# A change to a kernel

A Trainium2 kernel in Tile. Each change is traced through the code before it is run; then its result is given, and at the end why.

## The inputs

From the reference program:

~~~python
D_MODEL = 1024
BATCH = 1
SEQ = 256
DEPTH = 1
MEM_LEN = 256
CHUNK = 64
ML_HEADS = 4
ML_DV = D_MODEL // ML_HEADS
ML_DQK = ML_DV // 2
ML_QK_W = ML_HEADS * ML_DQK
ML_V_W = ML_HEADS * ML_DV
GDN_DK = 128
GDN_DV = 128
GDN_QK_HEADS = D_MODEL // GDN_DK
GDN_V_HEADS = 2 * GDN_QK_HEADS
GDN_QK_W = GDN_QK_HEADS * GDN_DK
GDN_V_W = GDN_V_HEADS * GDN_DV
GDN_CONV_CH = 2 * GDN_QK_W + GDN_V_W
CONV_K = 4
XA_HEADS = 4
XA_DH = D_MODEL // XA_HEADS
N_EXPERTS = 32
TOP_K = 4
D_EXPERT = D_MODEL
SWIGLU_LIMIT = 7.0
SWIGLU_ALPHA = 1.702
MOE_BLOCK = 256
DN_ALPHA = (2 * DEPTH) ** 0.25
DN_BETA = (8 * DEPTH) ** -0.25
LN_EPS = 1e-5
RMS_EPS = 1e-6
IN_SPLITS = (ML_QK_W, ML_QK_W, ML_V_W, ML_V_W, 2 * ML_HEADS,
             GDN_CONV_CH, GDN_V_W, GDN_V_HEADS, GDN_V_HEADS, D_MODEL, D_MODEL)
IN_W = sum(IN_SPLITS)
kernel_name = 'hybrid_mlstm_gdn_xattn_moe_deepnorm'
~~~

The reference program's inputs, by name, type and shape:

~~~text
x: float32 [1, 256, 1024]
mem: float32 [1, 256, 1024]
ln_in_g: float32 [1024]
ln_in_b: float32 [1024]
w_in: float32 [1, 1024, 11304]
ml_gate_bias: float32 [1, 8]
ml_norm_g: float32 [1, 1024]
gdn_conv_w: float32 [1, 4, 4096]
gdn_a_log: float32 [1, 16]
gdn_dt_bias: float32 [1, 16]
gdn_norm_g: float32 [1, 128]
w_branch_ml: float32 [1, 1024, 1024]
w_branch_gdn: float32 [1, 2048, 1024]
w_mix_out: float32 [1, 1024, 1024]
ln1_g: float32 [1, 1024]
ln1_b: float32 [1, 1024]
xa_wq: float32 [1, 1024, 1024]
xa_wk: float32 [1, 1024, 1024]
xa_wv: float32 [1, 1024, 1024]
xa_wo: float32 [1, 1024, 1024]
ln2_g: float32 [1, 1024]
ln2_b: float32 [1, 1024]
w_router: float32 [1, 1024, 32]
b_router: float32 [1, 32]
w_gu: float32 [1, 32, 1024, 2048]
b_gu: float32 [1, 32, 2048]
w_dn: float32 [1, 32, 1024, 1024]
b_dn: float32 [1, 32, 1024]
ln3_g: float32 [1, 1024]
ln3_b: float32 [1, 1024]
~~~

## The kernel

This version passes the check below. Parts that the changes do not touch are left out, as marked.

~~~python
from contextlib import ExitStack
import concourse.bass as bass
import concourse.tile as tile
from concourse import mybir
from concourse._compat import with_exitstack
F32 = mybir.dt.float32
F32R = mybir.dt.float32r
BF16 = mybir.dt.bfloat16
I32 = mybir.dt.int32
U32 = mybir.dt.uint32
AF = mybir.ActivationFunctionType
OP = mybir.AluOpType
AX = mybir.AxisListType
PSUM = bass.MemoryType.PSUM
DRAM = bass.MemoryType.DRAM
S = 256
D = 1024
KT = 8
CH = 64
NCH = S // CH
HQ = 8
HV = 16
MH = 4
NE = 32
CAP = 64
ALPHA = 2.0 ** 0.25
NEG = -1.0e30
RING = 21
ORD = "qqqkqkkkvvvvvvvvmmmmmmmm"
JY = 2
FILL = ["", "", "g", "", "u", ""]
IY = 4
R1 = 7
GB = 2
GR = 0
GK = 1
KD = (1, 0, 1, 0, 1, 1, 0, 1)
KS = 10
DS = 6
LN1Y = 2
GM_PRE = 3
R0 = 2
LY = 3
LY0 = 2
LY1 = 1
RY = [1, 0, 1, 1, 1, 2]
LK = 2
MQ0, MK0, MV0, MO0, MIF0 = 0, 512, 1024, 2048, 3072
CV0, GZ0, GA0, GM0, GG0 = 3080, 7176, 9224, 9256, 10280
class Block:
    def __init__(self, w2d, r0, c0, x, tm=False, first=True, last=True, evac=None, before=None, after=None):
        self.w2d, self.r0, self.c0, self.x, self.tm = w2d, r0, c0, x, tm
        self.first, self.last, self.evac, self.before, self.after = first, last, evac, before, after
        self.ps, self.half_evac = None, None
@with_exitstack
def tile_layer(ctx: ExitStack, tc: tile.TileContext, A, out, stop=None):
# ... lines 57 to 61 left out
    const = ctx.enter_context(tc.tile_pool(name="const", bufs=1))
    keep = ctx.enter_context(tc.tile_pool(name="keep", bufs=1))
    dram = ctx.enter_context(tc.tile_pool(name="dram", bufs=1, space=DRAM))
    pctx = ctx.enter_context(ExitStack())
    psum = pctx.enter_context(tc.tile_pool(name="psum", bufs=1, space=PSUM))
    sm = ctx.enter_context(tc.tile_pool(name="small", bufs=2))
    rctx = ctx.enter_context(ExitStack())
    wpool = rctx.enter_context(tc.tile_pool(name="wpool", bufs=1, side="right"))
    act1 = rctx.enter_context(tc.tile_pool(name="act1", bufs=6, side="right"))
    tctx = ctx.enter_context(ExitStack())
    TMP = [tctx.enter_context(tc.tile_pool(name="tmp", bufs=9, side="right"))]
    lctx = ctx.enter_context(ExitStack())
    act2 = lctx.enter_context(tc.tile_pool(name="act2", bufs=9))
    mk_pool = lctx.enter_context(tc.tile_pool(name="mix_small", bufs=1))
    def ps_proj(name):
        return psum.tile([128, 512], F32, name=name, tag="pp", bufs=3)
    def ps_misc(name):
        return psum.tile([128, 512], F32, name=name, tag="pt", bufs=5)
    def a1(shape, dt, name):
        return act1.tile(shape, dt, name=name, tag="a1")
    def a2(shape, dt, name):
        return act2.tile(shape, dt, name=name, tag="a2")
    def t2(shape, name, dt=F32):
        return TMP[-1].tile(shape, dt, name=name, tag="t2")
    def bcast_row(dst, ap1d):
        nc.gpsimd.dma_start(dst, bass.AP(tensor=ap1d.tensor, offset=ap1d.offset, ap=[[0, 128], [1, D]]))
    def dump(t):
        nc.sync.dma_start(out[0].rearrange("(t p) d -> p t d", p=128), t)
    blocks = []
    sides = []
    def load(b, by_cols=False):
        b.raw = wpool.tile([128, KT, 256], F32, name="w_raw", tag="w_raw", bufs=2)
        b.hi, b.lo = [], []
        for c in range(2 if by_cols else 0):
            cs = slice(c * 128, (c + 1) * 128)
            nc.sync.dma_start(b.raw[:, :, cs],
                              b.w2d[b.r0:b.r0 + D, b.c0 + c * 128:b.c0 + (c + 1) * 128].rearrange("(k p) c -> p k c", p=128))
        for kh in range(0 if by_cols else 2):
            r0 = b.r0 + kh * 512
            nc.sync.dma_start(b.raw[:, 4 * kh:4 * kh + 4],
                              b.w2d[r0:r0 + 512, b.c0:b.c0 + 256].rearrange("(k p) c -> p k c", p=128))
    def split_part(b, c):
        if b.tm:
            shape, raw = [128, 4, 256], b.raw[:, 4 * c:4 * c + 4]
        else:
            shape, raw = [128, KT, 128], b.raw[:, :, c * 128:(c + 1) * 128]
        sp = wpool.tile([128, 2] + shape[1:], F32R, name="w_sp", tag="w_sp", bufs=4)
        hi, lo = sp[:, 0], sp[:, 1]
        nc.scalar.copy(hi, raw)
        nc.vector.tensor_sub(lo, raw, hi)
        b.hi.append(hi)
        b.lo.append(lo)
    def half(b, c, ks=None):
        xh, xl = b.x
        if b.ps is None:
# ... lines 117 to 134 left out
    def step_sides():
        for g in list(sides):
            try:
                next(g)
            except StopIteration:
                sides.remove(g)
    def drain(g):
        if g in sides:
            for _ in g:
                pass
            sides.remove(g)
    def spawn(g):
        sides.append(g)
        try:
            next(g)
        except StopIteration:
            sides.remove(g)
        return g
    def run_blocks(seq, ahead=()):
        full = list(seq) + list(ahead)
        def get(i):
            return full[i] if i < len(full) else None
# ... lines 157 to 183 left out
    def evac_now(gen):
        for _ in gen:
            pass
    ident = const.tile([128, 128], F32, name="ident")
    imj = mk_pool.tile([128, 128], F32, name="imj")
    nc.gpsimd.iota(imj, pattern=[[1, 128]], base=0, channel_multiplier=-1, allow_small_or_imprecise_dtypes=True)
    nc.vector.tensor_scalar(ident, imj, 0.0, None, op0=OP.is_equal)
    ones = const.tile([128, 128], F32, name="ones")
    nc.vector.memset(ones, 1.0)
    eps_ln = const.tile([128, 1], F32, name="eps_ln")
    nc.vector.memset(eps_ln, 1e-5)
    tri = const.tile([128, 128], BF16, name="tri")
    nc.gpsimd.tensor_scalar(tri, imj, 0.0, None, op0=OP.is_gt)
    ones_b = const.tile([128, 128], BF16, name="ones_b")
    nc.gpsimd.memset(ones_b, 1.0)
    eps_rms = const.tile([128, 1], F32, name="eps_rms")
# ... lines 200 to 204 left out
    hres = keep.tile([128, 2, D], F32, name="hres")
    def affine_col(dst, src, g, b, on_act):
        if on_act:
            nc.scalar.activation(dst, src, AF.Identity, bias=b, scale=g)
        else:
            nc.vector.tensor_scalar(dst, src, g, b, op0=OP.mult, op1=OP.add)
# ... lines 211 to 226 left out
    def gen_affine(gb, g, b, n):
        bcast_row(gb[:, 0], g)
        bcast_row(gb[:, 1], b)
        for _ in range(n):
            yield
        for t in range(2):
            yield
            nc.vector.tensor_mul(hres[:, t], hres[:, t], gb[:, 0])
            yield
            nc.vector.tensor_add(hres[:, t], hres[:, t], gb[:, 1])
    def small_params():
        P = {}
        P["gb_r"] = t2([16, 128], "gb_r")
        for i, nm in enumerate(("ln_in_g", "ln_in_b")):
            nc.gpsimd.dma_start(P["gb_r"][8 * i:8 * i + 8], A[nm].rearrange("(k p) -> k p", p=128))
        rb = P["rb"] = mk_pool.tile([128, 2], F32, name="rb")
        nc.gpsimd.memset(rb, 0.0)
        def col(dst, ap, off, n, step):
            nc.gpsimd.dma_start(dst, bass.AP(tensor=ap.tensor, offset=ap.offset + off, ap=[[step, n], [1, 1]]))
        col(rb[0:4, 0:1], A["ml_gate_bias"], 0, 4, 1)
# ... lines 247 to 250 left out
        P["smif"] = mk_pool.tile([128, KT, 8], F32, name="smif")
        P["sgab"] = mk_pool.tile([128, KT, 32], F32, name="sgab")
# ... lines 253 to 260 left out
    P = small_params()
# ... lines 262 to 265 left out
    mask128 = mk_pool.tile([128, 128], F32, name="mask128")
    nc.vector.tensor_scalar(mask128, imj, 0.0, NEG, op0=OP.is_lt, op1=OP.mult)
    mask_t = mk_pool.tile([128, CH], F32, name="mask_t")
    mask_n = mk_pool.tile([128, CH], F32, name="mask_n")
# ... lines 270 to 273 left out
    sel_m = mk_pool.tile([MH, MH, 128], F32, name="sel_m")
    nc.vector.tensor_copy(sel_m, ident[:MH, :MH][:, :, None].to_broadcast([MH, MH, 128]))
    sel_p = a2([16, HQ, 2, 64], F32, "sel_p")
    r16 = mk_pool.tile([16, 2, HQ], F32, name="r16")
    nc.vector.tensor_copy(r16, ident[:16, :16].rearrange("r (p h) -> r p h", p=2))
    nc.vector.tensor_copy(sel_p, r16.rearrange("r p h -> r h p")[:, :, :, None].to_broadcast([16, HQ, 2, 64]))
    rst = mk_pool.tile([96, 2, 3, HQ], F32, name="rst")
# ... lines 281 to 283 left out
    sgn = mk_pool.tile([128, 1], F32, name="sgn")
# ... lines 285 to 297 left out
    kT_d = dram.tile([128, KT * S], F32, name="kT_d")
    memT_d = dram.tile([2, 128, KT * S], F32R, name="memT_d")
    C = {}
    def gen_ln_in():
        st = sm.tile([128, 2, 2, 6], F32, name="ln_st0")
        mv = sm.tile([128, 2, 4], F32, name="ln_mv0")
        for _ in range(LY0):
# ... lines 305 to 311 left out
        for _ in range(LY1):
# ... lines 313 to 315 left out
        pg = ps_misc("ps_gbin")
        nc.tensor.transpose(pg[:, :16], P["gb_r"], ident[:16, :16])
        gbc = mk_pool.tile([128, 16], F32, name="gbc_in")
        nc.vector.tensor_copy(gbc, pg[:, :16])
        for _ in range(LY):
            yield
        for i, _ in enumerate(transpose_split(hres, hT_hi, hT_lo, gbc)):
            if i % LK == LK - 1:
                yield
    def ev_xk(u):
        def f(ps):
            nc.scalar.copy(kT_sp[:, 2 * u:2 * u + 2], ps)
            if u == 3:
                for i, m in enumerate((memT_hi, memT_lo)):
                    nc.gpsimd.dma_start(memT_d[i], m.rearrange("p k t -> p (k t)"))
                nc.gpsimd.dma_start(kT_d, kT_sp.rearrange("p k t -> p (k t)"))
            return
            yield
        return f
    def gen_rows0():
        fac = C["fac"] = mk_pool.tile([128, 1], F32, name="fac")
# ... lines 337 to 343 left out
        cw = C["cw"] = mk_pool.tile([128, 4, 32], F32, name="cw")
        nc.vector.tensor_copy(cw, pv[:, 0:128].rearrange("p (j t) -> p j t", j=4))
        ng = C["ng"] = mk_pool.tile([128, 9], F32, name="ng")
# ... lines 347 to 349 left out
    def gen_rows():
# ... lines 351 to 356 left out
        stack = C["stack"] = mk_pool.tile([96, S], F32, name="stack")
        nc.vector.memset(stack, 0.0)
        L = slice(64, 112)
        R = a2([128, 8, S], F32, "row_tmp")
# ... lines 361 to 371 left out
        for _ in range(RY[0]):
# ... lines 373 to 376 left out
        for _ in range(RY[1]):
# ... lines 378 to 384 left out
        for _ in range(RY[2]):
# ... lines 386 to 390 left out
        for _ in range(RY[3]):
            yield
        gam = stack[0:16]
        pg = ps_misc("ps_gcol")[:, :NCH * 24].rearrange("p (c q h) -> p c q h", c=NCH, q=3)
# ... lines 395 to 398 left out
        gcol = C["gcol"] = mk_pool.tile([128, NCH, 3, HQ], F32, name="gcol")
        nc.vector.tensor_copy(gcol, pg)
        edec = C["edec"] = mk_pool.tile([128, NCH, HQ], F32, name="edec")
        nc.vector.tensor_sub(edec, gcol[:, :, 2], gcol[:, :, 0])
        nc.scalar.activation(edec, edec, AF.Exp)
        egam = C["egam"] = mk_pool.tile([128, NCH, HQ], F32, name="egam")
        nc.scalar.activation(egam, gcol[:, :, 0], AF.Exp)
        for _ in range(RY[4]):
# ... lines 407 to 410 left out
        mc = C["mc"] = mk_pool.tile([MH, S], F32, name="mc")
# ... lines 412 to 414 left out
        for _ in range(RY[5]):
# ... lines 416 to 425 left out
        egt = C["egt"] = mk_pool.tile([128, NCH, HV], F32, name="egt")
        nc.scalar.activation(egt, pe1, AF.Exp)
        mflo = C["mflo"] = mk_pool.tile([128, 2, MH], F32, name="mflo")
        nc.scalar.activation(mflo, pc[:, :, 1], AF.Exp, scale=-1.0)
        mcol = C["mcol"] = mk_pool.tile([128, 2, MH], F32, name="mcol")
# ... lines 431 to 455 left out
    ss = mk_pool.tile([128, NCH, 16], F32, name="ss")
    one_col = mk_pool.tile([128, 63], F32, name="one_col")
    nc.gpsimd.memset(one_col, 0.0)
    nc.gpsimd.memset(one_col[:, 31:32], 1.0)
    ss_sel = mk_pool.tile([64, 8, 2], F32, name="ss_sel")
# ... lines 461 to 464 left out
    b2 = mk_pool.tile([128, NCH, HQ], F32, name="b2")
    begam = mk_pool.tile([128, NCH, HQ], F32, name="begam")
    rbeta = mk_pool.tile([128, NCH, HQ], F32, name="rbeta")
    def conv_taps(ps, ch0):
        cw = C["cw"]
        y = t2([128, 2, S], "cv_y")
        for c in range(2):
            nc.scalar.activation(y[:, c], ps[:, c], AF.Copy, scale=cw[:, 3, ch0 + c:ch0 + c + 1])
        for j in range(1, 4):
            for c in range(2):
                nc.vector.scalar_tensor_tensor(y[:, c, j:], ps[:, c, :S - j], cw[:, 3 - j, ch0 + c:ch0 + c + 1],
                                               y[:, c, j:], op0=OP.mult, op1=OP.add)
        return y
# ... lines 478 to 525 left out
    def gen_kk():
        e_t, e_n, gcol = C["e_t"], C["e_n"], C["gcol"]
        yield
        t = sm.tile([128, NCH, HQ], F32, name="b2_t")
# ... lines 530 to 547 left out
    def gen_inv():
        a_n = C["e_n"]
        an2 = a_n.rearrange("p h c j -> p (h c) j")
        a_d = dram.tile([4, 32, 32, 32], F32, name="a_d")
# ... lines 552 to 561 left out
        for _ in range(4):
# ... lines 563 to 574 left out
        xt_d = dram.tile([4, 32, 32, 32], F32, name="xt_d")
        x_d = dram.tile([2, 32, 32, 32], F32, name="x_d")
# ... lines 577 to 587 left out
        for _ in range(IY):
# ... lines 589 to 627 left out
    oss = mk_pool.tile([128, NCH, HQ], F32, name="oss")
    def gen_scan():
# ... lines 630 to 633 left out
        for c in range(NCH):
            V = {}
            def key_state(g):
                gs = slice(4 * g, 4 * g + 4)
                p = ps_misc("ps_ks").rearrange("p (h d) -> p h d", h=4)
                for k in range(4):
                    for par in range(2):
                        nc.tensor.matmul(p[par * 64:par * 64 + 64, k], kq[g][:, k, c, 0], st[:, 4 * g + k, par],
                                         start=True, stop=True)
                t1 = t2([128, 4, 128], "sc_t")
                nc.vector.tensor_mul(t1, p, begam[:, c, gs][:, :, None].to_broadcast([128, 4, 128]))
                nc.vector.tensor_sub(vP[g][:, :, c], vP[g][:, :, c], t1)
# ... lines 646 to 705 left out
        t = sm.tile([128, NCH, HQ], F32, name="os_t")
# ... lines 707 to 721 left out
    M = {}
    def ev_mqk(u):
        def f(ps):
            if "qk" not in M:
                M["qk"] = a1([128, 2, MH, S], F32, "mqk")
            nc.scalar.activation(M["qk"][:, u // 2, 2 * (u % 2):2 * (u % 2) + 2], ps, AF.Copy,
                                 scale=1.0 if u < 2 else 128.0 ** -0.5)
            return
            yield
        return f
    def ev_mv(u):
        def f(ps):
            if "v" not in M:
                M["v"] = a1([128, 2, MH, 256], F32, "mvt")
            nc.scalar.copy(M["v"][:, :, u], ps)
            return
            yield
        return f
    def gen_mlstm():
        mqk, mvt, mc, mcol, mflo = M["qk"], M["v"], C["mc"], C["mcol"], C["mflo"]
        hm = M["h"] = a1([128, 2, D], F32, "hm")
        v4 = mk_pool.tile([128, 3, MH, 2], F32, name="ml_v")
        E = {}
# ... lines 745 to 791 left out
    def ev_gm(u):
        def f(ps):
            if "gm" not in M:
                M["gm"] = a1([128, KT, S], F32, "gm")
            nc.scalar.activation(M["gm"][:, 2 * u:2 * u + 2], ps, AF.Sigmoid)
            return
            yield
        return f
# ... lines 800 to 821 left out
    def ev_yml(u):
        def f(ps):
            m = M["gm"][:, 2 * u:2 * u + 2]
            nc.vector.tensor_mul(m, m, ps)
            return
            yield
        return f
    og = []
    def ev_gz(u):
        def f(ps):
            drain(C["scan"])
            if len(og) <= u // 4:
                og.append((a2([128, KT, S], F32R, f"og_hi{u // 4}"), a2([128, KT, S], F32R, f"og_lo{u // 4}")))
            sg = t2([128, 2, S], "gate_s")
            nc.scalar.activation(sg, ps, AF.Silu)
            hi, lo = og[u // 4]
            ks = slice(2 * (u % 4), 2 * (u % 4) + 2)
            nc.vector.tensor_mul(sg, sg, C["oT"][u // 4][:, ks])
            yield
            nc.scalar.copy(hi[:, ks], sg)
            nc.vector.tensor_sub(lo[:, ks], sg, hi[:, ks])
        return f
    mT = []
    def ev_gg(u):
        def f(ps):
            if "gg" not in M:
                M["gg"] = a1([128, 4, 2, S], F32, "gg")
            nc.scalar.activation(M["gg"][:, u], ps, AF.Sigmoid)
            return
            yield
        return f
    def ev_yg(u):
        def f(ps):
            if not mT:
                mT.extend([a1([128, KT, S], F32R, "mT_hi"), a1([128, KT, S], F32R, "mT_lo")])
            sg = M["gg"][:, u]
            ks = slice(2 * u, 2 * u + 2)
            for c in range(2):
                nc.vector.tensor_mul(sg[:, c], sg[:, c], ps[c])
            nc.vector.tensor_add(sg, sg, M["gm"][:, ks])
            nc.scalar.copy(mT[0][:, ks], sg)
            nc.vector.tensor_sub(mT[1][:, ks], sg, mT[0][:, ks])
            return
            yield
        return f
    LN = {}
    def ev_res(which, u):
        def f(ps, t=slice(0, 2)):
            if which not in LN:
                LN[which] = (sm.tile([128, 2, 4, 6], F32, name=f"ln_st{which}"), sm.tile([128, 2, 4], F32, name=f"ln_mv{which}"))
            cs = slice(u * 256, (u + 1) * 256)
            nc.vector.scalar_tensor_tensor(hres[:, t, cs], hres[:, t, cs], ALPHA, ps, op0=OP.mult, op1=OP.add)
            for i in (range(2) if isinstance(t, slice) else [t]):
                nc.vector.bn_stats(LN[which][0][:, i, u], hres[:, i, cs])
            return
            yield
        return f
    def ev_norm(which):
        def f(ps, t):
            for _ in ev_res(which, 3)(ps, t):
                pass
            st, mv = LN[which]
            nc.vector.bn_aggr(mv[:, t, 0:2], st[:, t])
            nc.scalar.activation(mv[:, t, 2:3], mv[:, t, 1:2], AF.Sqrt, bias=eps_ln)
            nc.vector.reciprocal(mv[:, t, 3:4], mv[:, t, 2:3])
            nc.vector.tensor_scalar(hres[:, t], hres[:, t], mv[:, t, 0:1], mv[:, t, 3:4], op0=OP.subtract, op1=OP.mult)
        return f
# ... lines 889 to 914 left out
    for i, _ in enumerate(transpose_split(mt, memT_hi, memT_lo)):
# ... lines 916 to 922 left out
    def start_kk():
        def g():
            yield from gen_kk()
            yield from gen_inv()
            while C.get("v_done", 0) < HQ:
                yield
            yield from gen_scan()
        C["scan"] = spawn(g())
    conv[KS].before = start_kk
    def start_decay():
        spawn(gen_decay())
# ... lines 934 to 959 left out
    XA = {}
    def load_mem2():
        for i in range(2):
            XA["m"] = XA.get("m", ()) + (a1([128, KT, S], F32R, f"memT2_{i}"),)
            nc.gpsimd.dma_start(XA["m"][i].rearrange("p k t -> p (k t)"), memT_d[i])
# ... lines 965 to 975 left out
    TMP.append(rctx.enter_context(tc.tile_pool(name="tmp2", bufs=7, side="right", reuse_waits="tile")))
    late = ctx.enter_context(tc.tile_pool(name="late", bufs=1, reuse_waits="tile"))
    ring1 = ctx.enter_context(tc.tile_pool(name="ring1", bufs=R1, reuse_waits="tile"))
    xctx = ctx.enter_context(ExitStack())
    xa2 = xctx.enter_context(tc.tile_pool(name="xa2", bufs=3, reuse_waits="tile"))
    def ax(shape, dt, name):
        return xa2.tile(shape, dt, name=name, tag="ax")
    W = {"n": 0, "pool2": None, "t": {}}
    LOADS = [(0, i) for i in range(8)]
    for e in range(1, NE + 1):
        LOADS += [(e, i) for i in range(8) if e < NE] + [(e - 1, i) for i in range(8, 12)]
    def load_expert_tile():
        n = W["n"]
        if n >= NE * 12:
            return
        W["n"] += 1
        e, i = LOADS[n]
        r = n if n < RING - 1 else (list(range(8)) + [RING - 1] + list(range(8, RING - 1)))[(n - RING + 1) % RING]
        if r < R1:
            w = ring1.tile([128, 2 * D], F32, name="ew1", tag="ew1")
        elif r < R1 + 6:
            w = a1([128, 2 * D], F32, "ew2")
        elif r < R1 + 8:
            w = wpool.tile([128, 2 * D], F32, name="ew3", tag="w_raw", bufs=2)
        elif r < R1 + 12:
            w = wpool.tile([128, 2 * D], F32, name="ew4", tag="w_sp", bufs=4)
        else:
            w = W["pool2"].tile([128, 2 * D], F32, name="ew5", tag="ew5")
        if i < 8:
            nc.sync.dma_start(w, A["w_gu"][0, e, i * 128:(i + 1) * 128, :])
        else:
            k = i - 8
            for q in range(2) if n == NE * 12 - 1 else [slice(0, 2)]:
                nc.sync.dma_start(w.rearrange("p (k c) -> p k c", k=2)[:, q],
                                  A["w_dn"][0, e, k * 256:(k + 1) * 256, :].rearrange("(p k) c -> p k c", k=2)[:, q])
        W["t"][e, i] = w
    gbr = late.tile([32, 128], F32, name="gbr")
    for i, nm in enumerate(("ln1_g", "ln1_b", "ln2_g", "ln2_b")):
        nc.gpsimd.dma_start(gbr[8 * i:8 * i + 8], A[nm].rearrange("o (k p) -> (o k) p", p=128))
    gbc = late.tile([128, 32], F32, name="gbc")
    wr = late.tile([128, KT, NE], F32, name="wr")
    nc.gpsimd.dma_start(wr, A["w_router"][0].rearrange("(k p) e -> p k e", p=128))
    br = late.tile([1, NE], F32, name="br")
    nc.gpsimd.dma_start(br, A["b_router"])
    bgu = late.tile([128, 512], F32, name="bgu")
    for g in range(4):
        nc.gpsimd.dma_start(bgu[g * 32:(g + 1) * 32], A["b_gu"][0, :, g * 512:(g + 1) * 512])
    bdn = late.tile([128, 512], F32, name="bdn")
# ... lines 1024 to 1026 left out
    io32 = late.tile([128, NE], F32, name="io32")
    nc.gpsimd.iota(io32, pattern=[[1, NE]], base=0, channel_multiplier=0, allow_small_or_imprecise_dtypes=True)
    io64 = late.tile([128, CAP], F32, name="io64")
    nc.gpsimd.iota(io64, pattern=[[1, CAP]], base=1, channel_multiplier=0, allow_small_or_imprecise_dtypes=True)
    def affine2(dst, src, k, on_act):
        affine_col(dst, src, gbc[:, 16 + k:17 + k], gbc[:, 24 + k:25 + k], on_act)
    def gen_ln1():
        pg2 = ps_misc("ps_g2")
        nc.tensor.transpose(pg2[:, :32], gbr, ident[:32, :32])
        nc.vector.tensor_copy(gbc, pg2[:, :32])
        hi = XA["h_hi"] = a1([128, KT, S], F32R, "h1T_hi")
        lo = XA["h_lo"] = a1([128, KT, S], F32R, "h1T_lo")
        for _ in range(LN1Y):
            yield
        yield from transpose_split(hres, hi, lo, gbc)
        kT = XA["kT"] = a1([128, KT, S], F32, "kT")
        nc.gpsimd.dma_start(kT.rearrange("p k t -> p (k t)"), kT_d)
        yield from gen_affine(ax([128, 2, D], F32, "ln1_gb"), A["ln1_g"], A["ln1_b"], 6)
    RT = {}
    def gen_router():
        pb = ps_misc("ps_rb")
        nc.tensor.matmul(pb[:NE, 0:1], br, ones[0:1, 0:1], start=True, stop=False)
        for k in range(KT):
            nc.tensor.matmul(pb[:NE, 0:1], wr[:, k], gbc[:, 24 + k:25 + k], start=False, stop=k == KT - 1)
        rb = RT["b"] = late.tile([NE, 1], F32, name="rbias")
        nc.vector.tensor_copy(rb, pb[:NE, 0:1])
# ... lines 1053 to 1060 left out
    def ev_xv(u):
        def f(ps):
            if "v" not in XA:
                XA["v"] = a1([128, 2, D], F32, "xv")
            nc.scalar.copy(XA["v"][:, :, u * 256:(u + 1) * 256], ps)
            return
            yield
        return f
    def attention(hd, q):
# ... lines 1070 to 1074 left out
        v4 = sm.tile([128, 2, 4], F32, name="x_v")
# ... lines 1076 to 1090 left out
        pT = t2([128, 2, S], "x_pT")
        nc.scalar.copy(pT, ppt)
        yield
        po = ps_misc("ps_xo").rearrange("p (d t) -> p d t", d=2)
        for d in range(2):
            for m in range(2):
                c0 = hd * 256 + d * 128
                nc.tensor.matmul(po[:, d], XA["v"][:, m, c0:c0 + 128], pT[:, m], start=m == 0, stop=m == 1)
        ks = slice(2 * hd, 2 * hd + 2)
        nc.scalar.copy(XA["o"][0][:, ks], po)
        nc.vector.tensor_sub(XA["o"][1][:, ks], po, XA["o"][0][:, ks])
    def ev_xq(u):
        def f(ps):
            q = t2([128, 2, S], "x_q")
            nc.scalar.activation(q, ps, AF.Copy, scale=1.0 / 16.0)
            yield
            yield from attention(u, q)
        return f
# ... lines 1109 to 1111 left out
    def fetch(to):
        def f():
            if W["n"] < to:
                load_expert_tile()
        return f
    def fetch_all(to):
        def f():
            while W["n"] < to:
                load_expert_tile()
        return f
    for b in xv_b + xq_b:
        b.before = fetch(R1)
# ... lines 1124 to 1126 left out
    run_blocks(xv_b[:3], att[:2])
    while "kT" not in XA:
        next(g_ln1)
    for b in xq_b:
# ... lines 1131 to 1134 left out
    for b in wo_b[:2]:
        b.ps = [(ps_proj if b is wo_b[0] else ps_misc)("ps_proj%d" % c)[:, :256] for c in range(2)]
    load(wo_b[2])
    fetch_all(4 + R1)()
# ... lines 1139 to 1149 left out
    for g in list(sides):
        drain(g)
    wo_b[2].ps = [(ps_misc if c else ps_proj)("ps_proj%d" % c)[:, :256] for c in range(2)]
    half(wo_b[2], 0, range(4))
    for u in range(2):
# ... lines 1155 to 1172 left out
    moe = ctx.enter_context(tc.tile_pool(name="moe", bufs=1, reuse_waits="tile"))
    W["pool2"] = ctx.enter_context(tc.tile_pool(name="ring4", bufs=RING - 12 - R1, reuse_waits="tile"))
    zT = W["pool2"].tile([128, KT, S], F32, name="zT", tag="ew5")
    fetch_all(RING - 1)()
    z = hres
    def to_zT(t, ps2):
        for kq in range(2):
            ps = ps2[kq].rearrange("p (k t) -> p k t", k=4)
            for k in range(4):
                kk = 4 * kq + k
                nc.tensor.transpose(ps[:, k], z[:, t, kk * 128:(kk + 1) * 128], ident)
            (nc.vector.tensor_copy if t and kq else nc.scalar.copy)(zT[:, 4 * kq:4 * kq + 4, t * 128:(t + 1) * 128], ps)
    def logits(t, ps):
        for k in range(KT):
            nc.tensor.matmul(ps[:NE, 0:128], RT["w"][:, k], zT[:, k, t * 128:(t + 1) * 128], start=k == 0, stop=k == KT - 1)
        row = t2([NE, 128], "lg_r")
        nc.scalar.activation(row, ps[:NE, 0:128], AF.Identity, bias=RT["b"])
        LT.append(row)
    LT = []
    def logits_t(t, ps):
        nc.tensor.transpose(ps[:, 256:256 + NE], LT[t], ident[:NE, :NE])
        return ps[:, 256:256 + NE]
# ... lines 1195 to 1197 left out
    psum = ctx.enter_context(tc.tile_pool(name="psum2", bufs=1, space=PSUM, reuse_waits="tile"))
    pacc = [[psum.tile([128, 512], F32, name=f"pacc{t}{n}") for n in range(2)] for t in range(2)]
    def ps_x(name):
        return psum.tile([128, 512], F32, name=name, tag="px", bufs=2)
    def ps_gu(name):
        return psum.tile([128, 512], F32, name=name, tag="pgu", bufs=2)
    top = moe.tile([128, 2, 8], F32, name="top")
    tix = moe.tile([128, 2, 8], U32, name="tix")
    oh4 = moe.tile([128, 2, 4, NE], F32, name="oh4")
    rtb = moe.tile([128, 2, NE], BF16, name="rtb")
    def residual(t, n):
        for k in range(4):
            nc.tensor.matmul(pacc[t][n][:, k * 128:(k + 1) * 128], zT[:, 4 * n + k, t * 128:(t + 1) * 128],
                             RT["dg"][n][:, k], start=k == 0, stop=False, skip_group_check=True)
    def gu_bias(e, i):
        w = ps_gu("ps_u" if i else "ps_g")
        for n in range(2):
            g = 2 * i + n
            nc.tensor.matmul(w[n * 64:n * 64 + 64],
                             ident[g * 32:(g + 1) * 32, g * 32 + e:g * 32 + e + 1].to_broadcast([NE, CAP]),
                             bgu[g * 32:(g + 1) * 32], start=True, stop=False,
                             tile_position=(g * 32, n * 64))
        return w
    gu0 = []
    def fill(i):
        for c in FILL[i]:
            if c in "gu":
                gu0.append(gu_bias(0, "gu".index(c)))
            else:
                residual(*divmod(int(c), 2))
    pos = moe.tile([128, 2, NE], F32, name="pos")
    EB = 2
    XG = {}
    def selection(b, t):
        if b not in XG:
            XG[b] = (moe.tile([128, 2, EB, CAP], F32, name="oh"), moe.tile([128, KT, EB, CAP], F32, name="xg"), {})
        nc.vector.tensor_tensor(XG[b][0][:, t], io64[:, None, :].to_broadcast([128, EB, CAP]),
                                pos[:, t, b * EB:(b + 1) * EB][:, :, None].to_broadcast([128, EB, CAP]), op=OP.is_equal)
    def gathered(b, t, ks):
        oh, xg, ps = XG[b]
        for k in ks:
            if k // 4 not in ps:
                ps[k // 4] = ps_x("ps_xg").rearrange("p (k e) -> p k e", k=4)
            nc.tensor.matmul(ps[k // 4][:, k % 4], z[:, t, k * 128:(k + 1) * 128], oh[:, t].rearrange("p e s -> p (e s)"),
                             start=t == 0 and k % 4 == 0, stop=t == 1, skip_group_check=True)
        if t:
            for k in ks:
                affine2(xg[:, k].rearrange("p e s -> p (e s)"), ps[k // 4][:, k % 4], k, bool(k % 2))
    def gather(b):
        for t in range(2):
            selection(b, t)
        for kp in range(2):
            for t in range(2):
                gathered(b, t, range(4 * kp, 4 * kp + 4))
    pp = pacc[1][1][:, :3 * NE].rearrange("p (t e) -> p t e", t=3)
    def choose(t, lg):
        nc.vector.max(top[:, t], lg)
        nc.vector.max_index(tix[:, t], top[:, t], lg)
        nc.vector.tensor_tensor(oh4[:, t], io32[:, None, :].to_broadcast([128, 4, NE]),
                                tix[:, t, 0:4][:, :, None].to_broadcast([128, 4, NE]), op=OP.is_equal)
        with nc.allow_low_precision("counts of 0 and 1"):
            nc.vector.tensor_reduce(rtb[:, t], oh4[:, t].rearrange("p k e -> p e k"), axis=AX.X, op=OP.add)
    def slots(t):
        nc.tensor.matmul(pp[:, t], tri, rtb[:, t], start=not t, stop=True, skip_group_check=True)
        nc.vector.scalar_tensor_tensor(pos[:, t], pp[:, t], 1.0, rtb[:, t], op0=OP.add, op1=OP.mult)
        selection(0, t)
    lgp = ps_x("ps_lg")
    logits(0, lgp)
    fill(0)
    to_zT(1, [ps_gu("ps_zT") for _ in range(2)])
    fill(1)
    choose(0, logits_t(0, lgp))
    lgp = ps_x("ps_lg")
    logits(1, lgp)
    slots(0)
    choose(1, logits_t(1, lgp))
    gathered(0, 0, range(4))
    fill(2)
    nc.tensor.matmul(pp[:, 1], ones_b, rtb[:, 0], start=True, stop=False, skip_group_check=True)
    if GB == 0:
        gathered(0, 0, range(4, 8))
# ... lines 1279 to 1287 left out
    def gather_rest():
        if GB == 3:
            gathered(0, 0, range(4, 8))
        gathered(0, 1, range(4, 8))
        for t in range(2):
            nc.tensor.matmul(pp[:, 2], ones_b, rtb[:, t], start=not t, stop=bool(t), skip_group_check=True)
        nc.scalar.copy(cnt, pp[:, 2])
    cnt = moe.tile([128, NE], F32, name="cnt")
    if GR < 0:
        gather_rest()
    w4 = moe.tile([128, 2, 4], F32, name="w4")
    wsum = moe.tile([128, 2, 2], F32, name="wsum")
    gate = moe.tile([128, 2, NE], F32, name="gate")
    ov = moe.tile([128, NE], F32, name="ov")
    zr32 = moe.tile([128, NE], F32, name="zr32")
    rank = moe.tile([128, NE], F32, name="rank")
    nov = moe.tile([1, 1], I32, name="nov")
    gov = moe.tile([128, 2, NE], F32, name="gov")
# ... lines 1306 to 1319 left out
    def gates_transposed():
        pgt = ps_x("ps_gT")
        gT = t2([128, S], "gT")
        g2 = t2([128, 2, 2, 64], "g2")
        nc.vector.memset(g2, ALPHA)
        nc.vector.tensor_copy(g2[:, :, :, 0:NE], gate[:, :, None, :].to_broadcast([128, 2, 2, NE]))
        for t in range(2):
            nc.tensor.transpose(pgt[:, t * 128:(t + 1) * 128], g2[:, t].rearrange("p a e -> p (a e)"), ident)
        nc.vector.tensor_copy(gT, pgt[:, :S])
        return gT
    def swiglu(pg, pu):
        g = t2([128, 512], "sw_g")
        nc.vector.tensor_scalar(g, pg, 7.0, None, op0=OP.min)
        sg = t2([128, 512], "sw_s")
        nc.scalar.activation(sg, g, AF.Sigmoid, scale=1.702)
        u = t2([128, 512], "sw_u")
        nc.vector.tensor_scalar(u, pu, 7.0, -7.0, op0=OP.min, op1=OP.max)
        nc.vector.scalar_tensor_tensor(g, u, 1.0, g, op0=OP.add, op1=OP.mult)
        nc.vector.tensor_mul(g, g, sg)
        return g
    def combine(e, ct, y, ts=range(2)):
        for t in ts:
            for n in range(2):
                q = slice(n * 64, n * 64 + 64)
                nc.tensor.matmul(pacc[t][n], ct[q, t * 128:(t + 1) * 128], y[q], start=False, stop=e == NE - 1,
                                 skip_group_check=True)
    st3 = moe.tile([128, 2, 2, 6], F32, name="ln_st3")
    mv3 = moe.tile([128, 2, 2], F32, name="ln_mv3")
    sd3 = moe.tile([128, 2], F32, name="ln_sd3")
    nb3 = moe.tile([128, 1], F32, name="ln_nb3")
    def last_norm(gb3, yo):
        def stats(t, n):
            nc.vector.bn_stats(st3[:, t, n], pacc[t][n])
            if n:
                nc.vector.bn_aggr(mv3[:, t], st3[:, t])
                nc.scalar.activation(sd3[:, t:t + 1], mv3[:, t, 1:2], AF.Sqrt, bias=eps_ln)
        def scaled(t, n):
            ns = slice(n * 512, (n + 1) * 512)
            nc.vector.scalar_tensor_tensor(yo[:, t, ns], pacc[t][n], mv3[:, t, 0:1], gb3[:, 0, ns],
                                           op0=OP.subtract, op1=OP.mult)
        def shifted(t, n):
            ns = slice(n * 512, (n + 1) * 512)
            nc.vector.scalar_tensor_tensor(yo[:, t, ns], yo[:, t, ns], sd3[:, t:t + 1], gb3[:, 1, ns],
                                           op0=OP.mult, op1=OP.add)
        def store(t, n):
            ns = slice(n * 512, (n + 1) * 512)
            nc.sync.dma_start(out[0, t * 128:(t + 1) * 128, ns], yo[:, t, ns])
        stats(0, 0)
        stats(0, 1)
        stats(1, 0)
        nc.vector.reciprocal(sd3[:, 0:1], sd3[:, 0:1])
        nc.vector.scalar_tensor_tensor(nb3, mv3[:, 0, 0:1], -1.0, sd3[:, 0:1], op0=OP.mult, op1=OP.mult)
        v = yo[:, 0, 0:512]
        nc.scalar.activation(v, pacc[0][0], AF.Identity, bias=nb3, scale=sd3[:, 0:1])
        nc.gpsimd.tensor_mul(v, v, gb3[:, 0, 0:512])
        nc.gpsimd.tensor_add(v, v, gb3[:, 1, 0:512])
        stats(1, 1)
        scaled(0, 1)
        nc.vector.reciprocal(sd3[:, 1:2], sd3[:, 1:2])
        shifted(0, 1)
        store(0, 1)
        store(0, 0)
        for n in range(2):
            scaled(1, n)
            shifted(1, n)
            store(1, n)
    def overflow(n_ov, cur, ovt, brow, ovw):
        hT, aT = ovt[:, 0], ovt[:, 1]
        sel = moe.tile([128, NE], F32, name="ov_sel")
        gc = moe.tile([128, 4], F32, name="ov_gc")
        scr = moe.tile([128, NE], F32, name="ov_scr")
        eid = moe.tile([1, 1], I32, name="ov_eid")
        with tc.If(n_ov > 0, preferred_fallthrough_block=False), tc.For_i(0, n_ov, 1):
            nc.vector.scalar_tensor_tensor(sel, rank, cur, ov, op0=OP.is_equal, op1=OP.mult)
            nc.vector.tensor_scalar(cur, cur, 1.0, None, op0=OP.add)
            for t in range(2):
                nc.vector.scalar_tensor_tensor(scr, gov[:, t], 1.0, sel, op0=OP.mult, op1=OP.mult,
                                               accum_out=gc[:, t:t + 1])
            nc.vector.scalar_tensor_tensor(scr, io32, 1.0, sel, op0=OP.mult, op1=OP.mult, accum_out=gc[:, 2:3])
            nc.vector.tensor_copy(eid, gc[0:1, 2:3])
            ev = nc.sync.value_load(eid[0:1, 0:1], min_val=0, max_val=NE - 1)
            nc.sync.dma_start(brow, A["b_gu"][0, bass.ds(ev, 1)])
            nw = 0
            for t in range(2):
                for k in range(0, KT, 4):
                    ps = ps_x("ov_hT")
                    for i in range(4):
                        nc.tensor.transpose(ps[:, i * 128:(i + 1) * 128], z[:, t, (k + i) * 128:(k + i + 1) * 128], ident)
                    for i in range(4):
                        affine2(hT[:, k + i], ps[:, i * 128:(i + 1) * 128], k + i, bool(i % 2))
                for j in range(2):
                    pgu = [ps_gu("ov_g"), ps_gu("ov_u")]
                    for i in range(2):
                        c0 = i * D + j * 512
                        nc.tensor.matmul(pgu[i], ones[0:1, :], brow[:, c0:c0 + 512], start=True, stop=False)
                    for k in range(KT):
                        w = ovw[nw % 2].rearrange("p (i c) -> p i c", i=2)[:, :, :512]
                        nw += 1
                        src = A["w_gu"][0, bass.ds(ev, 1), k * 128:(k + 1) * 128, :]
                        src = src.rearrange("o p (i c) -> p (o i) c", i=2)[:, :, j * 512:(j + 1) * 512]
                        nc.sync.dma_start(w, src)
                        for i in range(2):
                            nc.tensor.matmul(pgu[i], hT[:, k], w[:, i], start=False, stop=k == KT - 1)
                    a = swiglu(pgu[0], pgu[1])
                    pa = ps_x("ov_pa")
                    for b in range(4):
                        nc.tensor.transpose(pa[:, b * 128:(b + 1) * 128], a[:, b * 128:(b + 1) * 128], ident)
                    nc.scalar.copy(aT[:, 4 * j:4 * j + 4].rearrange("p b s -> p (b s)"), pa)
                py = [ps_gu("ov_y0"), ps_gu("ov_y1")]
                for k in range(KT):
                    w = ovw[nw % 2][:, :D]
                    nw += 1
                    nc.sync.dma_start(w, A["w_dn"][0, bass.ds(ev, 1), k * 128:(k + 1) * 128, :].rearrange("o p c -> (o p) c"))
                    for n in range(2):
                        nc.tensor.matmul(py[n], aT[:, k], w[:, n * 512:(n + 1) * 512], start=k == 0, stop=k == KT - 1)
                for n in range(2):
                    ysb = t2([128, 512], "ov_ys")
                    nc.scalar.activation(ysb, py[n], AF.Copy, scale=gc[:, t:t + 1])
                    nc.vector.tensor_add(pacc[t][n], pacc[t][n], ysb)
    def front(e):
        oh, xg = XG[e // EB][:2]
        ei = e % EB
        wt = W["t"]
        og = t2([128, 2, 2, CAP], "ohg")
        def gated():
            for t in range(2):
                nc.vector.tensor_scalar(og[:, t], oh[:, t, ei:ei + 1].to_broadcast([128, 2, CAP]),
                                        gate[:, t, e:e + 1], None, op0=OP.mult)
        if e:
            gated()
        pg, pu = [gu_bias(e, i) for i in range(2)] if e else gu0
        for k in range(KT):
            for w, c0 in ((pg, 0), (pu, D)):
                for n in range(2):
                    nc.tensor.matmul(w[n * 64:n * 64 + 64], xg[:, k, ei], wt[e, k][:, c0 + n * 512:c0 + (n + 1) * 512],
                                     start=False, stop=k == KT - 1)
            if e == 0:
                if k == GR:
                    gather_rest()
                if k == GK:
                    gates()
                    gated()
            if e == 0 and k == 4:
                gT = gates_transposed()
        if e == 0:
            for t in range(2):
                for n in range(2):
                    if str(2 * t + n) not in "".join(FILL):
                        residual(t, n)
        a = swiglu(pg, pu)
        if e == 0:
            for t in range(2):
                for n in range(2):
                    q = slice(n * 64, n * 64 + 33)
                    nc.tensor.matmul(pacc[t][n], gT[q, t * 128:(t + 1) * 128], bdn[q], start=False, stop=False,
                                     skip_group_check=True)
        return a, og
    def turn(a):
        pa = ps_x("ps_aT")
        av = a.rearrange("p (h q j) -> p h j q", h=2, j=2)
        for b in range(4):
            nc.tensor.transpose(pa[:, b * 128:(b + 1) * 128], av[:, b // 2, b % 2], ident)
        aT = t2([128, 4, 2, CAP], "aT")
        nc.scalar.copy(aT.rearrange("p b n s -> p (b n s)"), pa)
        return aT
    def scatter(og):
        pc = ps_x("ps_ct")
        for t in range(2):
            nc.tensor.transpose(pc[:, t * 128:(t + 1) * 128], og[:, t].rearrange("p a s -> p (a s)"), ident)
        ct = t2([128, S], "ct")
        nc.vector.tensor_copy(ct, pc[:, :S])
        return ct
    def down(e, aT):
        wt = W["t"]
        py = ps_x("ps_y")
        for k in range(KT):
            wd = wt[e, 8 + k // 2].rearrange("p (k c) -> p k c", k=2)[:, k % 2]
            for n in range(2):
                nc.tensor.matmul(py[n * 64:n * 64 + 64], aT[:, k % 4, k // 4], wd[:, n * 512:(n + 1) * 512],
                                 start=k == 0, stop=k == KT - 1)
        y = t2([128, 512], "y")
        nc.scalar.copy(y, py)
        return y
    aT = ct = None
    for e in range(NE):
        while W["n"] < min(NE * 12, 12 * e + 8 + RING - (e == 0)):
            load_expert_tile()
        if e == NE - 1:
            gb3 = ring1.tile([128, 2, D], F32, name="ln3_gb", tag="ew1")
            for i, nm in enumerate(("ln3_g", "ln3_b")):
                row = A[nm]
                nc.sync.dma_start(gb3[:, i], bass.AP(tensor=row.tensor, offset=row.offset, ap=[[0, 128], [1, D]]))
            n_ov = nc.values_load(nov[0:1, 0:1], min_val=0, max_val=NE)
            cur = moe.tile([128, 1], F32, name="cur")
            nc.vector.memset(cur, 1.0)
            yo = a1([128, 2, D], F32, "yo")
            ovt = a1([128, 2, KT, 128], F32, "ov_t")
            brow = a1([128, 2 * D], F32, "ov_b")[0:1]
            ovw = [a1([128, 2 * D], F32, "ov_w") for _ in range(2)]
        a, og = front(e)
        y = down(e - 1, aT) if e else None
        aT = turn(a)
        if e:
            combine(e - 1, ct, y)
        ct = scatter(og)
        if e % EB == EB - 1 and e + 1 < NE:
            gather(e // EB + 1)
    while W["n"] < NE * 12:
        load_expert_tile()
    combine(NE - 1, ct, down(NE - 1, aT))
    overflow(n_ov, cur, ovt, brow, ovw)
    last_norm(gb3, yo)
_INS = ['x', 'mem', 'ln_in_g', 'ln_in_b', 'w_in', 'ml_gate_bias', 'ml_norm_g', 'gdn_conv_w', 'gdn_a_log',
        'gdn_dt_bias', 'gdn_norm_g', 'w_branch_ml', 'w_branch_gdn', 'w_mix_out', 'ln1_g', 'ln1_b',
        'xa_wq', 'xa_wk', 'xa_wv', 'xa_wo', 'ln2_g', 'ln2_b', 'w_router', 'b_router', 'w_gu', 'b_gu',
        'w_dn', 'b_dn', 'ln3_g', 'ln3_b']
def kernel(**inputs):
    import numpy as _np
# ... lines 1538 to 1540 left out
    from concourse.bass_utils import run_bass_kernel_spmd as _run
    nc = _bacc.Bacc("TRN2", target_bir_lowering=False, num_devices=1)
    arrays, aps = {}, {}
    for name in _INS:
        a = _np.ascontiguousarray(inputs[name])
        arrays[f"in_{name}_dram"] = a
        aps[name] = nc.dram_tensor(f"in_{name}_dram", a.shape, _mybir.dt.from_np(a.dtype), kind="ExternalInput").ap()
    out = nc.dram_tensor("out_0_dram", (1, S, D), _mybir.dt.from_np(_np.dtype("float32")), kind="ExternalOutput").ap()
# ... lines 1549 to 1553 left out
~~~

## The check

Each version is built for the chip and then run in the instruction-level simulator with its race detector on. The run must end, and the outputs must be finite and agree with the reference within bounds. A version can fail by a data race, a semaphore race, a deadlock, NaN or inf, wrong values, a read of memory that it has not written, or a refusal by the build. The simulator fills memory that was never written with NaN and refuses most reads of bytes that still belong to an earlier tile. Tile gives a tile its slot at its first write; tiles of one tag take their slots in the order in which the code first writes them, while other ready work may be reordered; a deadlock over slots is found when the kernel is built. The race detector takes semaphore waits and drains, with what follows from them, as order. Queue order serves between TensorE's matmuls and transposes, except in the row-tile case below; on another engine it does not order a compute instruction's write after an earlier compute instruction's read, whatever the distance. It also counts as data races, when nothing orders them, two engines on one PSUM bank and 32-partition quadrant, reads included; two matmuls from different row tiles of one tiling mode into one bank and quadrant; and two Pool instructions in which different Q7 cores both read or both write the same 16 partitions, the cores being counted from each operand's start partition. A wait on an engine's compute instruction covers its earlier compute instructions. Most reads of SBUF or PSUM bytes last written under another tensor's name are refused, padding included.

## Change 1, to the kernel above

~~~diff
--- before.py
+++ after.py
@@ -1413,7 +1413,7 @@
                         c0 = i * D + j * 512
                         nc.tensor.matmul(pgu[i], ones[0:1, :], brow[:, c0:c0 + 512], start=True, stop=False)
                     for k in range(KT):
-                        w = ovw[nw % 2].rearrange("p (i c) -> p i c", i=2)[:, :, :512]
+                        w = ovw[:, nw % 2].rearrange("p (i c) -> p i c", i=2)
                         nw += 1
                         src = A["w_gu"][0, bass.ds(ev, 1), k * 128:(k + 1) * 128, :]
                         src = src.rearrange("o p (i c) -> p (o i) c", i=2)[:, :, j * 512:(j + 1) * 512]
@@ -1427,7 +1427,7 @@
                     nc.scalar.copy(aT[:, 4 * j:4 * j + 4].rearrange("p b s -> p (b s)"), pa)
                 py = [ps_gu("ov_y0"), ps_gu("ov_y1")]
                 for k in range(KT):
-                    w = ovw[nw % 2][:, :D]
+                    w = ovw[:, nw % 2]
                     nw += 1
                     nc.sync.dma_start(w, A["w_dn"][0, bass.ds(ev, 1), k * 128:(k + 1) * 128, :].rearrange("o p c -> (o p) c"))
                     for n in range(2):
@@ -1489,45 +1489,61 @@
         ct = t2([128, S], "ct")
         nc.vector.tensor_copy(ct, pc[:, :S])
         return ct
-    def down(e, aT):
+    def down(e, aT, py, ks=range(KT)):
         wt = W["t"]
-        py = ps_x("ps_y")
-        for k in range(KT):
+        for k in ks:
             wd = wt[e, 8 + k // 2].rearrange("p (k c) -> p k c", k=2)[:, k % 2]
             for n in range(2):
                 nc.tensor.matmul(py[n * 64:n * 64 + 64], aT[:, k % 4, k // 4], wd[:, n * 512:(n + 1) * 512],
                                  start=k == 0, stop=k == KT - 1)
+    def rows_out(py, last=False):
         y = t2([128, 512], "y")
-        nc.scalar.copy(y, py)
+        nc.scalar.copy(y[:, :256] if last else y, py[:, :256] if last else py)
+        if last:
+            nc.vector.tensor_copy(y[:, 256:], py[:, 256:])
         return y
     aT = ct = None
     for e in range(NE):
         while W["n"] < min(NE * 12, 12 * e + 8 + RING - (e == 0)):
             load_expert_tile()
-        if e == NE - 1:
-            gb3 = ring1.tile([128, 2, D], F32, name="ln3_gb", tag="ew1")
-            for i, nm in enumerate(("ln3_g", "ln3_b")):
-                row = A[nm]
-                nc.sync.dma_start(gb3[:, i], bass.AP(tensor=row.tensor, offset=row.offset, ap=[[0, 128], [1, D]]))
+        if e == NE // 2:
             n_ov = nc.values_load(nov[0:1, 0:1], min_val=0, max_val=NE)
             cur = moe.tile([128, 1], F32, name="cur")
             nc.vector.memset(cur, 1.0)
-            yo = a1([128, 2, D], F32, "yo")
-            ovt = a1([128, 2, KT, 128], F32, "ov_t")
-            brow = a1([128, 2 * D], F32, "ov_b")[0:1]
-            ovw = [a1([128, 2 * D], F32, "ov_w") for _ in range(2)]
+        if e == NE - 1:
+            break
         a, og = front(e)
-        y = down(e - 1, aT) if e else None
+        if e:
+            py = ps_x("ps_y")
+            down(e - 1, aT, py)
+            y = rows_out(py)
         aT = turn(a)
         if e:
             combine(e - 1, ct, y)
         ct = scatter(og)
         if e % EB == EB - 1 and e + 1 < NE:
             gather(e // EB + 1)
-    while W["n"] < NE * 12:
-        load_expert_tile()
-    combine(NE - 1, ct, down(NE - 1, aT))
+    gb3 = W["pool2"].tile([128, 2, D], F32, name="ln3_gb", tag="ew5")
+    for i, nm in enumerate(("ln3_g", "ln3_b")):
+        row = A[nm]
+        nc.sync.dma_start(gb3[:, i], bass.AP(tensor=row.tensor, offset=row.offset, ap=[[0, 128], [1, D]]))
+    ovt = a1([128, 2, KT, 128], F32, "ov_t")
+    brow = a1([128, 2 * D], F32, "ov_b")[0:1]
+    ovw = a1([128, 2, D], F32, "ov_w")
     overflow(n_ov, cur, ovt, brow, ovw)
+    a, og = front(NE - 1)
+    ct_l = scatter(og)
+    py = ps_x("ps_y")
+    down(NE - 2, aT, py, range(4))
+    aT_l = turn(a)
+    down(NE - 2, aT, py, range(4, KT))
+    y = rows_out(py)
+    py = ps_x("ps_y")
+    down(NE - 1, aT_l, py, range(2))
+    combine(NE - 2, ct, y)
+    down(NE - 1, aT_l, py, range(2, KT))
+    combine(NE - 1, ct_l, rows_out(py, True))
+    yo = a1([128, 2, D], F32, "yo")
     last_norm(gb3, yo)
 _INS = ['x', 'mem', 'ln_in_g', 'ln_in_b', 'w_in', 'ml_gate_bias', 'ml_norm_g', 'gdn_conv_w', 'gdn_a_log',
         'gdn_dt_bias', 'gdn_norm_g', 'w_branch_ml', 'w_branch_gdn', 'w_mix_out', 'ln1_g', 'ln1_b',
~~~

### Trace

1. Hunks in order.
 - `w = ovw[:, nw % 2]...` (twice): two tiles become halves of one tile.
 - `down` takes `py` and `ks`; `rows_out` evacuates, in two parts when `last`.
 - `n_ov`, `cur` move to e = 16; the loop breaks at e = 31.
 - `gb3` moves from ring1 tag `ew1` to pool2 tag `ew5`.
 - `ovt`, `brow`, `ovw` (tag `a1`) come after the loop; `overflow` runs before expert 31.
 - Experts 30 and 31 are finished by hand, with `py` split (tag `px`) and `yo` allocated last.

2. Shapes of `ovw`. The tile is `[128, 2, D]`, 8192 bytes per partition, equal to `[128, 2 * D]`. `ovw[:, 0]` is [128, 1024]; the rearrange gives [128, 2, 512]. The source, `"o p (i c) -> p (o i) c"` cut to 512 columns, is also [128, 2, 512]. The matmul's `w[:, i]` is [128, 512]. In the down part `w` is [128, 1024], against a source of 1024 columns. Per `t`, `nw` advances 16 + 8 = 24, so 48 per trip; the halves alternate without a break, including from `w_gu` to `w_dn`. The DMA into half 0 at nw = 2 must follow the matmuls reading it at nw = 0; these are accesses to one tile, which Tile tracks as a write after reads. The shapes and hazards close.

3. Are all weights loaded without the e = 31 trip? At e = 30 the bound is min(384, 360 + 8 + 21 = 389) = 384, so all 384 loads are written there. The e = 31 trip loads nothing and then breaks. The removed trailing `while` had nothing left to do.

4. What do the rings hold then? (30,0..7) are n = 356..363, (29,8..11) are 364..367, (31,0..7) are 368..375, (30,8..11) are 376..379, (31,8..11) are 380..383. The index is (n − 20) % 21: n = 363 gives 7, so r = 7; 364 gives r = 20; 365..369 give r = 8..12; 370..375 give r = 13..18; 376 gives r = 19; 377..383 give r = 0..6.
 Pool `ew5` therefore holds (29,8) and (30,8). `gb3` needs one slot. (29,8) is last read by `down(29)`, issued in trip 30, before `gb3`. (30,8) is read only later, but it is not the slot needed.

5. Tag `a1`, six slots: (30,7), (29,9), (29,10), (29,11), (31,0), (31,1). `ovt`, `brow` and `ovw` need three, and `yo` makes four. The first four occupants are read by `front(30)` and `down(29)`, both before the overflow. (31,0) and (31,1) stay for `front(31)`. The old code asked for five; the new code asks for four. Could the loads themselves stall across the If? The last seven (r = 0..6) replace (30,0..6), read by `front(30)`, also before the overflow. No cycle here.

6. Tag `t2`, seven slots. aT30 and ct30 now stay live across `overflow`, whose body writes `g, sg, u` four times and `ysb` four times. Does this lock? Tile allocates from a free pool, so two held slots leave five; the body holds at most `g`, `sg`, `u` and a `ysb` or two, each released inside the body. A strict rotation would run into aT30, but the allocator is described as a free pool. After the If: og31, g, sg, u with aT30 and ct30 make six; `ct_l` is the seventh; `sg` and `u` are released by `swiglu`, giving `aT_l` and y30 their room. y31 follows once og31 and g are gone. It fits.

7. Tag `px`, two banks. pc31 takes one and py30 the other. pa needs pc31 released, by the VectorE copy to `ct_l`; that copy depends on no later matmul. Then `down(30, 4..7)` continues py30. py31 needs a bank: pa's after the `aT_l` copy, or py30's after `rows_out`. Neither waits on py31. At no point are three needed.

8. Split `down`: `start=k == 0` fires only in the first part, `stop=k == KT - 1` only in the second. Between the parts, the transposes or combines write other banks, so nothing clears py's bits. The two `n` halves are in partitions 0–63 and 64–127, different quadrants. `aT_l` is written before `down(31)` reads it.

9. `overflow` now does `nc.vector.tensor_add(pacc[t][n], pacc[t][n], ysb)` while the accumulation is still open; `combine(30)` and `combine(31)` follow with `start=False`. Is the addition lost? The Trainium skill (PSUM) says VectorE writes neither set nor clear the written bits, and a matmul without `first_mm` adds onto engine-written data where the bit is set. Who set them? `residual` starts each bank at k = 0 and writes all four 128-column strips; `combine` writes all 512 columns. No later `start=True` targets `pacc`. So the bits are set and the sum survives. The mid-group read is also legal when synchronised, and these matmuls carry `skip_group_check=True`. The order of the sum is merely changed.

10. `rows_out(py, True)`: ScalarE reads columns 0–255 and VectorE 256–511 of one bank and the same quadrants. On the chip that is a PSUM collision if the two overlap. Does anything order them? Both operands are slices of one tile, and Tile's bank tracker serialises any same-bank pair of two engines within a tensor. So the second copy waits for the first. The writes to `y` are disjoint columns, and `combine(31)` waits on both. The suspicion closes on the tracker.

11. `n_ov` at e = 16: `nov` comes from the routing code. The body of `gates` is left out, but it is called in `front(0)` at `k == GK`, sixteen trips earlier. `cur` is set to 1.0 once, and only `overflow` changes it. `ov`, `rank`, `gov` are `moe` tiles with one purpose each in the printed lines.

12. What does `front(31)` need after the If? XG[15], gathered at e = 29 for experts 30 and 31; no later gather replaces it, and `overflow` touches neither `oh` nor `xg`. `gu_bias(31)` needs the `pgu` banks, which `overflow` frees through `swiglu` and the `ysb` copies. `z`, `gbc`, `bgu` are only read. `ct_l` uses og31 before anything releases it. All experts are combined exactly once: 29 in trip 30, then 30 and 31 after.

13. `last_norm` reads `gb3`, loaded before the If, and `pacc` after `combine(31)`. `yo` is first written there. Its slot is the fourth of step 5.

14. Weighing. The riskiest accesses are the two-engine read of `py` in `rows_out`, closed by the same-tensor bank ordering, and the VectorE addition into open `pacc` groups, closed by the set bits and `start=False`. A residual doubt is how the builder treats slots held across the If, step 6. No fault follows from the printed lines; the forecast is a pass.

Verdict before the run: it passes the check (chance of passing: 82 in 100).

### Result

The version deadlocked.

~~~text
DeadlockException: Deadlock detected!
Tile sw_g_10596 (needed by I-10521, BassTileConditionalBlock from kernel.py::1392) is waiting for a slot of tag 't2' of pool 'tmp2' (bufs=7); only 2 of that tag's slots are held (by aT_10500, ct_10509), but this control-flow block can't start until as many are free as its body uses.
If the tiles on a line above must be live at the same time, raise bufs= for their tag or give some of them another tag.
  line 1565, in kernel: with _tile.TileContext(nc) as tc:
~~~

## Trying a fix

The conditional block is the `tc.If` of `overflow`. Its four unrolled `swiglu` calls create twelve `t2` tiles, `g`, `sg` and `u` each time, and four `ysb` bring this to sixteen, beginning with `sw_g`. Tag `t2` has 7 slots. `aT_10500` and `ct_10509`, left by `turn` and `scatter` for expert 30, hold 2, so five are free, and the message says that the block needs more before it starts. Their readers, `down(NE - 2, ...)` and `combine(NE - 2, ...)`, now follow the block, so neither can be released. Step 6 counted only tiles live together inside the body. Moving `overflow` ahead of these readers set it off. Both tiles can live outside `t2`. One `a1` slot suffices: the block needs three, weights (31,0) and (31,1) two, leaving one of six. More `bufs` would need space that the printed lines do not establish.

~~~diff
--- before.py
+++ after.py
@@ -1475,17 +1475,17 @@
                                      skip_group_check=True)
         return a, og
-    def turn(a):
+    def turn(a, held=None):
         pa = ps_x("ps_aT")
         av = a.rearrange("p (h q j) -> p h j q", h=2, j=2)
         for b in range(4):
             nc.tensor.transpose(pa[:, b * 128:(b + 1) * 128], av[:, b // 2, b % 2], ident)
-        aT = t2([128, 4, 2, CAP], "aT")
+        aT = t2([128, 4, 2, CAP], "aT") if held is None else held[:, 0:4]
         nc.scalar.copy(aT.rearrange("p b n s -> p (b n s)"), pa)
         return aT
-    def scatter(og):
+    def scatter(og, held=None):
         pc = ps_x("ps_ct")
         for t in range(2):
             nc.tensor.transpose(pc[:, t * 128:(t + 1) * 128], og[:, t].rearrange("p a s -> p (a s)"), ident)
-        ct = t2([128, S], "ct")
+        ct = t2([128, S], "ct") if held is None else held[:, 4:6].rearrange("p b n s -> p (b n s)")
         nc.vector.tensor_copy(ct, pc[:, :S])
         return ct
@@ -1518,8 +1518,9 @@
             down(e - 1, aT, py)
             y = rows_out(py)
-        aT = turn(a)
+        held = a1([128, 6, 2, CAP], F32, "held") if e == NE - 2 else None
+        aT = turn(a, held)
         if e:
             combine(e - 1, ct, y)
-        ct = scatter(og)
+        ct = scatter(og, held)
         if e % EB == EB - 1 and e + 1 < NE:
             gather(e // EB + 1)
~~~

At the block no `t2` tile remains held, so all 7 slots can be free, as before change 1. Tag `a1` then carries (31,0), (31,1), `held`, `ovt`, `brow` and `ovw`: exactly six. `yo` follows and takes a released slot. `held` needs 3072 bytes per partition in an 8192-byte slot. The remaining risk is a second fault after the block, in its register use or in the open `pacc` groups, which the build had not reached. Chance of passing: 80 in 100.

The patched version passed the check.

The run confirms that keeping expert 30's `aT` and `ct` out of tag `t2` lets the block be placed; how many slots its body counts is still not printed. The patched version was not run on a chip. The patch cures the fault for the check and keeps the change's order. It spends the spare `a1` slot, so `yo` must await a release. Finishing expert 30 before `overflow` would, by the same rule, also free both slots, so moving the tiles out of `t2` was not the only way; that version was not run.

## Why change 1 failed

The deciding rule comes from the message: a control-flow block can start only when as many slots of a tag are free as its body uses. What is live together inside the body does not settle the need at entry. The contents of a Tile `If` are scheduled as a discrete unit, so the readers that would free the two slots cannot run inside it, and the code places them after it.

In the kernel before the change, `combine(NE - 1, ct, down(NE - 1, aT))` preceded `overflow`, so no `t2` tile was live across it.

On a chip. The build stops while the instructions are being ordered, so no program exists and nothing reaches a chip.

The trace in hindsight. Step 6 reached the right tag and the right tiles. It set down that aT30 and ct30 "stay live across `overflow`", counted the `swiglu` and `ysb` writes correctly, and rightly found that "two held slots leave five". Its false step was from there to "It fits": it assumed that slots inside the block are handed out and returned one at a time, so that only the body's peak of live tiles counts.

That was never tested against the `tc.If` in `overflow`. The two slots held on entry and the releasing reads below the call were both in print, and called for asking what the block needs before it starts.

Step 14 kept the doubt about slots across the If but put it behind two PSUM concerns that were closed. Its "No fault follows from the printed lines" falls with step 6. The ring counts in steps 3 to 5 hold on recount; step 5's spare `a1` slot is the one that the patched version uses for `held`, and `yo` then takes a slot released later.

To carry over. When a change leaves a Tile control-flow block, such as an `If`, ahead of the last readers of earlier tiles, list the tags allocated inside its body and the slots of those tags still held on entry; the block needs its slots free before it starts, so a peak-live count inside the body is not enough.
